# A change to a kernel

A Trainium2 kernel in Tile. Each change is traced through the code before it is run; then its result is given, and at the end why.

## The inputs

From the reference program:

~~~python
D_MODEL = 1024
BATCH = 1
SEQ = 1024
DEPTH = 1
D_SSM = 384
SSM_GROUP = 16
N_SSM_GROUPS = D_SSM // SSM_GROUP
SSM_STATE = 64
POOL_WINDOWS = (2, 4, 8, 16)
N_POOL_GROUPS = len(POOL_WINDOWS)
POOL_GROUP = 64
D_POOL = N_POOL_GROUPS * POOL_GROUP
MAX_WINDOW = max(POOL_WINDOWS)
SGU_HEADS = 6
SGU_HEAD_DIM = 64
D_SGU = SGU_HEADS * SGU_HEAD_DIM
CHUNK = 128
D_MIX = D_SSM + D_POOL + D_SGU
D_IN = D_SSM + D_POOL + 2 * D_SGU
D_FF = ((8 * D_MODEL // 3 + 255) // 256) * 256
EPS = 1e-6
kernel_name = "hybrid_s5_pool_sgu_trunk"
_first_inputs = setup_inputs
_narrow_inputs = setup_inputs
~~~

The reference program's inputs, by name, type and shape:

~~~text
x: float32 [1, 1024, 1024]
g_mix: float32 [1, 1024]
w_in: float32 [1, 1024, 1408]
A_re: float32 [1, 24, 64]
A_im: float32 [1, 24, 64]
log_dt: float32 [1, 24]
B_re: float32 [1, 24, 64, 16]
B_im: float32 [1, 24, 64, 16]
C_re: float32 [1, 24, 16, 64]
C_im: float32 [1, 24, 16, 64]
D_skip: float32 [1, 384]
w_glu: float32 [1, 384, 384]
b_glu: float32 [1, 384]
w_pool: float32 [1, 4, 64, 64]
pool_scale: float32 [1, 256]
sgu_ln_g: float32 [1, 384]
sgu_ln_b: float32 [1, 384]
w_spatial: float32 [1, 6, 128, 128]
b_spatial: float32 [1, 6, 128]
w_out: float32 [1, 1024, 1024]
g_ffn: float32 [1, 1024]
w_gate: float32 [1, 1024, 2816]
w_up: float32 [1, 1024, 2816]
w_down: float32 [1, 2816, 1024]
g_final: float32 [1024]
~~~

## The kernel

This version passes the check below. Parts that the changes do not touch are left out, as marked.

~~~python
import math
from contextlib import ExitStack
import numpy as np
import concourse.bass as bass
import concourse.tile as tile
from concourse import mybir
from concourse._compat import with_exitstack
F32 = mybir.dt.float32
F32R = mybir.dt.float32r
I32 = mybir.dt.int32
AF = mybir.ActivationFunctionType
ALU = mybir.AluOpType
PSUM = bass.MemoryType.PSUM
P = 128
D = 1024
NT = 1024
KD = D // P
DFF = 2816
NF = DFF // P
D_SSM = 384
G = 24
CH = 16
NS = 64
L = 8
EPS = 1e-6
WINDOWS = (2, 4, 8, 16)
NCW, NCR, NCC, NDO, NDR = (int(v) for v in '0,1,6,9,24'.split(","))
N4, N5, NSB, NWO = (int(v) for v in '11,9,4,6'.split(","))
SEQ = '0v1woBu2uuup'
SEQ2 = 'aVYqYYAGb'
KA = [int(c) for c in '567']
KB = [k for k in (3, 4, 0, 1, 2, 5, 6, 7) if k not in KA]
ENG = dict(e.split(":") for e in 'sq:0,wq:001,tc:101,ts:010,m1:101,m2:001,ps:01010,vl:100,ln:0,wl:0,wo:0,vq:000,vv:111,vs:000,t1:0000,t2:0110,T2:0010,T3:0010,T4:0000,gs:1111,fl:0001,cq:0,pw:1,gz:0001,rs:0000,dg:0,am:00,fg:1001,fa:0011'.split(","))
NVT = 2
NWARM = 11
NTAIL = 4
@with_exitstack
def trunk(ctx: ExitStack, tc: tile.TileContext, A, O):
    nc = tc.nc
    V, S, GP, PE, SY = nc.vector, nc.scalar, nc.gpsimd, nc.tensor, nc.sync
    mult, add, sub = ALU.mult, ALU.add, ALU.subtract
    def en(key, i=0, default="0"):
        v = ENG.get(key, default)
        return GP if v[i % len(v)] == "1" else V
    def behind(first, *later):
        for i in later:
            tc.add_manual_dep(i.ins, first.ins.name, mybir.DependencyInfo(mybir.DependencyClass.NoSync, mybir.DependencyReason.DATA), reason="order")
    const = ctx.enter_context(tc.tile_pool(name="const", bufs=1))
    dram = ctx.enter_context(tc.tile_pool(name="dram", bufs=1, space=bass.MemoryType.DRAM))
    sc4, scK, scR = ExitStack(), ExitStack(), ExitStack()
    kst = scK.enter_context(tc.tile_pool(name="kst", bufs=1, side="right"))
    bigp = sc4.enter_context(tc.tile_pool(name="bigp", bufs=1))
    s4 = sc4.enter_context(tc.tile_pool(name="s4", bufs=N4))
    s5 = sc4.enter_context(tc.tile_pool(name="s5", bufs=N5))
    x1d = dram.tile([P, 8, 2, 512], F32, name="x1d")
    actd = dram.tile([NF // 2, 7, P, 512], F32, name="actd")
    td = dram.tile([NF // 2, 4, P, 512], F32, name="td")
    def slot(shape, dt, name):
        return s4.tile(shape, dt, tag="s4", name=name)
    def slot5(shape, dt, name):
        return s5.tile(shape, dt, tag="s5", name=name)
    ident = const.tile([P, P], F32, tag="ident", name="ident")
    ones = const.tile([P, P], F32, tag="ones", name="ones")
    pcol = const.tile([P, 32], F32, tag="pcol", name="pcol")
    ssm = kst.tile([P, 3, G], F32, tag="ssm", name="ssm")
    S.dma_start(pcol, A["pcol"])
    GP.memset(ones, 1.0)
    warm = const.tile([P, 1], F32, tag="warm", name="warm")
# ... lines 69 to 71 left out
    def rsqrt(dst, src, shape, pool, eng):
        bits = pool.tile(shape, I32, tag="rs_i", name="rs_i", bufs=2)
        t = pool.tile(shape, F32, tag="rs_t", name="rs_t", bufs=2)
        vh = pool.tile(shape, F32, tag="rs_v", name="rs_v", bufs=2)
        V.tensor_scalar(bits, src.bitcast(I32), -0.5, float(0x5F3759DF), mult, add)
        eng.tensor_scalar(vh, src, -0.5, None, mult)
        y = bits.bitcast(F32)
        for it in range(3):
            eng.tensor_tensor(t, y, y, mult)
            eng.tensor_tensor(t, t, vh, mult)
            o = dst if it == 2 else y
            eng.scalar_tensor_tensor(o, t, 1.5, y, add, mult)
    def inv_rms(dst, ss, pool, rest=None, e=V):
        bits = pool.tile([P, 1], I32, tag="ir_i", name="ir_i", bufs=3)
        t = pool.tile([P, 1], F32, tag="ir_t", name="ir_t", bufs=3)
        vh = pool.tile([P, 1], F32, tag="ir_v", name="ir_v", bufs=3)
# ... lines 88 to 97 left out
    def sm(name, dt=F32):
        return kst.tile([P, G], dt, tag="sm_" + name, name="sm_" + name)
# ... lines 100 to 117 left out
    def sincos(sn, cs, th, e):
        k, r, z, h, m, n, t, u = (sm(x) for x in ("sk", "sr", "sz", "sh", "smm", "snn", "st", "su"))
        RND = 12582912.0
# ... lines 121 to 152 left out
    pw = kst.tile([P, 2, 9, G], F32, tag="pw", name="pw")
    pw_r, pw_i = pw[:, 0], pw[:, 1]
    pw_is = kst.tile([P, 8, G], F32, tag="pw_is", name="pw_is")
    mag8 = sm("mag8")
    f_re, f_ims = sm("fre"), sm("fims")
    ecs = kst.tile([P, 8, 2, G], F32, tag="ecs", name="ecs")
    ec, es = ecs[:, :, 0], ecs[:, :, 1]
    def ssm_params():
# ... lines 161 to 188 left out
        t4, u4 = (kst.tile([P, 2, 4, G], F32, tag="pt_" + x, name="pt_" + x) for x in "tu")
# ... lines 190 to 206 left out
    def csquare(e, z, o):
        sq, d = (kst.tile([P, 2, G], F32, tag="q_" + x, name="q_" + x) for x in "sd")
# ... lines 209 to 220 left out
    def state_in(i):
# ... lines 222 to 224 left out
        def bb(t):
            return t[:, gs].unsqueeze(2).to_broadcast([P, G8, L, CH])
        def bw(t):
            return t[:, 0:8, gs].rearrange("p t g -> p g t").unsqueeze(3).to_broadcast([P, G8, L, CH])
# ... lines 229 to 231 left out
        for q in range(2):
            pw = py(f"wtr{i}{q}")
            for g in range(4):
                PE.transpose(pw[:, g * P:(g + 1) * P], wp[:, q * 4 + g].rearrange("p s c -> p (s c)"), ident)
            S.copy(w[:, q * 4:q * 4 + 4], pw.rearrange("p (g m) -> p g m", g=4))
        return w
# ... lines 238 to 258 left out
    xhl = [bigp.tile([P, 2, KD // 2, NT], F32R, tag=f"big{i}", name=f"xhl{i}") for i in range(2)]
    def xs(hl, k, c):
        return xhl[k // 4][:, hl, k % 4, c]
    psA = ExitStack()
    ps = psA.enter_context(tc.tile_pool(name="ps", bufs=1, space=PSUM))
    def pm(name, shape=(P, 512)):
        return ps.tile(list(shape), F32, tag="pm", name=name, bufs=4)
    def py(name, shape=(P, 512)):
        return ps.tile(list(shape), F32, tag="py", name=name, bufs=2)
    def px(name, shape=(P, 512)):
        return ps.tile(list(shape), F32, tag="px", name=name, bufs=2)
    scA = ExitStack()
    scV, scO = ExitStack(), ExitStack()
    pv = scV.enter_context(tc.tile_pool(name="pv", bufs=1))
    pa = scA.enter_context(tc.tile_pool(name="pa", bufs=1, side="right"))
    def mm3(out, lh, ll, rh, rl, start, stop, more=False):
        PE.matmul(out, lh, rh, start=start, stop=False, skip_group_check=more)
        PE.matmul(out, lh, rl, start=False, stop=False, skip_group_check=more)
        return PE.matmul(out, ll, rh, start=False, stop=stop, skip_group_check=more)
    def load_w(k, c0, n, e, eh=S):
        raw = pa.tile([P, 384], F32, tag="wraw", name=f"wraw{c0}_{k}", bufs=3)
        SY.dma_start(raw[:, :n], A["w_in"][k * P:(k + 1) * P, c0:c0 + n])
        w = pa.tile([P, 2, 384], F32R, tag="w3", name=f"w{c0}_{k}", bufs=8)
        (S.copy if eh is S else eh.tensor_copy)(w[:, 0, :n], raw[:, :n])
        e.tensor_tensor(w[:, 1, :n], raw[:, :n], w[:, 0, :n], sub)
        return w
    wm = py("warm")
    for i in range(NWARM):
        PE.matmul(wm[:, 0:P], ones, ones, start=True, stop=True)
    zap = [(pm if i < 4 else px)(f"za{i}") for i in range(6)]
    sqs = slot([P, NT], F32, "sqs")
    par = slot5([P, 2, G, CH], F32, "parB")
    btmp = slot5([P, 2, G, CH], F32, "btmp")
    for k in range(KD):
# ... lines 293 to 297 left out
        if k == 0:
            S.dma_start(ssm, A["ssm"])
            S.dma_start(ident, A["ident"])
            S.dma_start(par, A["sB"][:, 0:2])
        for c in halves:
# ... lines 303 to 311 left out
        for m in range(3):
            for h in range(2):
                ms, hs = slice(m * P, (m + 1) * P), slice(h * 512, (h + 1) * 512)
                mm3(zap[m * 2 + h], w[:, 0, ms], w[:, 1, ms], xs(0, k, hs), xs(1, k, hs), k == 0, k == KD - 1)
    zdram = dram.tile([D_SSM, 8, P], F32, name="zdram")
    zf = [slot([P, 8, P], F32, f"zf{m}") for m in range(3)]
    def zhalf(m, h):
        return zf[m].rearrange("p s j -> p j s")[:, h * 64:(h + 1) * 64]
    with tc.high_priority():
        for i in range(6):
            S.copy(zhalf(i // 2, i % 2), zap[i].rearrange("p (j s) -> p j s", s=8))
        pq = py("ssq", (P, 8))
        for n in range(8):
            PE.matmul(pq[:, n:n + 1], sqs[:, n * P:(n + 1) * P], ones[:, 0:1], start=True, stop=True)
        rstd = kst.tile([P, 8], F32, tag="rstd", name="rstd")
        msq = kst.tile([P, 8], F32, tag="msq", name="msq")
        V.tensor_scalar(msq, pq, 1.0 / D, EPS, mult, add)
        rsqrt(rstd, msq, [P, 8], const, V)
        dg = slot([P, 8, P], F32, "dg")
        V.tensor_tensor(dg, ident.unsqueeze(1).to_broadcast([P, 8, P]), rstd.unsqueeze(2).to_broadcast([P, 8, P]), mult)
        rsb = slot([P, NT], F32, "rsb")
        spread = []
        for hb in range(2):
            pr = py(f"rsb{hb}")
            for n in range(4):
                spread.append(PE.matmul(pr[:, n * P:(n + 1) * P], ones, dg[:, hb * 4 + n], start=True, stop=True))
            S.copy(rsb[:, hb * 512:(hb + 1) * 512], pr)
        for m in range(3):
# ... lines 340 to 345 left out
    bq = kst.tile([P, 2, G, CH], F32, tag="bq", name="bq")
    def bcc(a):
        return a.unsqueeze(2).to_broadcast([P, G, CH])
# ... lines 349 to 355 left out
    def load_u(i, slot5=slot5):
        u = slot5([P, G8, P], F32, f"u{i}")
        for s in range(8):
            src = zdram[i * P:(i + 1) * P, s].rearrange("(g c) j -> c g j", c=CH)
            (SY if s % 2 else S).dma_start(u[(7 - s) * CH:(8 - s) * CH], src)
        return u
    wsr = slot([P, 6, P], F32, "wsr")
    msk = pa.tile([P, P], F32, tag="msk", name="msk")
# ... lines 364 to 369 left out
    def swap(dst, src):
        SY.dma_start(dst[0:64], src[64:128])
        S.dma_start(dst[64:128], src[0:64])
    def scan_block(i):
# ... lines 374 to 379 left out
        for q in range(2):
            pxx = py(f"x{i}{q}")
            for g in range(4):
                gl = q * 4 + g
                PE.matmul(pxx[:, g * P:(g + 1) * P], w[:, gl], u[:, gl], start=True, stop=True)
            S.copy(h[:, q * 4:q * 4 + 4, 1:], pxx.rearrange("p (g m) -> p g m", g=4)[:, :, 0:P - 1])
        swap(hs, h)
# ... lines 387 to 398 left out
    def yt(k, h):
        if (k, h) not in yT:
            yT[k, h] = slot([P, 2, 512], F32R, f"yT{k}_{h}")
        return yT[k, h]
    def z_b():
        wb = [load_w(k, 384, 256, en('wl', k, '1')) for k in range(KD)]
        for m in range(2):
            ub.append(slot([P, NT], F32, f"ub{m}"))
            for h in range(2):
                pz = pm(f"zb{m}{h}")
                for k in range(KD):
                    ms, hs = slice(m * P, (m + 1) * P), slice(h * 512, (h + 1) * 512)
                    mm3(pz, wb[k][:, 0, ms], wb[k][:, 1, ms], xs(0, k, hs), xs(1, k, hs), k == 0, k == KD - 1)
                V.tensor_tensor(ub[m][:, hs], pz, rsb[:, hs], mult)
    wpr = pa.tile([P, 2, P], F32, tag="wpr", name="wpr")
    wph = kst.tile([P, 2, 2, P], F32R, tag="wph", name="wph")
    pinv = kst.tile([P, 2, 16], F32, tag="pinv", name="pinv")
# ... lines 416 to 419 left out
    def shifted_sum(e, dst, src, d, p0):
        e.tensor_tensor(dst[p0:, d:], src[p0:, d:], src[p0:, 0:NT - d], add)
        V.tensor_copy(dst[p0:, 0:d], src[p0:, 0:d])
    def pool_mix(m):
# ... lines 424 to 434 left out
        for h in range(2):
# ... lines 436 to 438 left out
            GP.tensor_tensor(phl[:, 1], w2[:, hs], phl[:, 0], sub)
            pz = px(f"pl{m}{h}")
            mm3(pz, wph[:, 0, m], wph[:, 1, m], phl[:, 0], phl[:, 1], True, True)
            y = yt(3 + m, h)
            S.mul(y[:, 0], pz, pscale[:, m:m + 1])
            V.scalar_tensor_tensor(y[:, 1], pz, pscale[:, m:m + 1], y[:, 0], mult, sub)
    lngb = pv.tile([P, 2, 384], F32, tag="lngb", name="lngb")
    S.dma_start(lngb, A["lngb"])
    st6 = kst.tile([P, 8, 6], F32, tag="st6", name="st6")
    mv = kst.tile([P, 8, 2], F32, tag="mv", name="mv")
    lrs = kst.tile([P, 8], F32, tag="lrs", name="lrs")
    wv, wu, mx = [], [], []
    def z_v(b):
# ... lines 452 to 454 left out
        vt = pv.tile([P, 4, 384], F32, tag="vt", name=f"vt{b}", bufs=NVT)
        for n in range(4 * b, 4 * b + 4):
            pz = pm(f"zv{n}")
            c = slice(n * P, (n + 1) * P)
            for k in range(KD):
                last = mm3(pz[:, 0:384], xs(0, k, c), xs(1, k, c), wv[k][:, 0], wv[k][:, 1], k == 0, k == KD - 1)
            if n == 0:
                behind(last, *spread)
            v = vt[:, n % 4]
            S.activation(v, pz[:, 0:384], AF.Gelu_apprx_tanh, scale=rstd[:, n:n + 1])
# ... lines 465 to 479 left out
        for h in range(6):
            pz = px(f"sp{h}{b}")
            c = slice((h % 2) * 64, (h % 2) * 64 + 64)
            mm3(pz[:, 0:256], wsh[:, h], wsl[:, h], vhl[h // 2][:, 0, :, c], vhl[h // 2][:, 1, :, c], True, True)
            S.activation(mx[h // 2][:, bs, c], pz[:, 0:256].rearrange("p (n d) -> p n d", n=4), AF.Identity, bias=bsp[:, h:h + 1])
    def z_u(n):
        if not wu:
            wu.extend(load_w(k, 640, 384, en('wl', k, '1')) for k in range(KD))
        pz = pm(f"zu{n}")
        c = slice(n * P, (n + 1) * P)
        for k in range(KD):
            mm3(pz[:, 0:384], xs(0, k, c), xs(1, k, c), wu[k][:, 0], wu[k][:, 1], k == 0, k == KD - 1)
        gu = pa.tile([P, 384], F32, tag="gu", name=f"gu{n}", bufs=2)
        S.activation(gu, pz[:, 0:384], AF.Gelu_apprx_tanh, scale=rstd[:, n:n + 1])
        pt = px(f"yc{n}", (P, 384))
        for i in range(3):
            V.tensor_tensor(gu[:, i * P:(i + 1) * P], gu[:, i * P:(i + 1) * P], mx[i][:, n], mult)
            PE.transpose(pt[:, i * P:(i + 1) * P], gu[:, i * P:(i + 1) * P], ident)
        h, c = n // 4, slice((n % 4) * P, (n % 4) * P + P)
        for i in range(3):
            y = yt(5 + i, h)
            S.copy(y[:, 0, c], pt[:, i * P:(i + 1) * P])
            V.tensor_tensor(y[:, 1, c], pt[:, i * P:(i + 1) * P], y[:, 0, c], sub)
    nwo = nwt = 0
    def wo_tile(name):
        nonlocal nwt
        nwt += 1
        return (po if (nwt - 1) % 6 < 3 else pb).tile([P, 2, 512], F32R, tag="wo", name=name, bufs=3)
    def load_wo(k, h):
        nonlocal nwo
        nwo += 1
        if nwo <= 3:
            raw = slot5([P, 2, 512], F32, f"oraw{k}_{h}")[:, 0]
        else:
            raw = pb.tile([P, 512], F32, tag="oraw", name=f"oraw{k}_{h}", bufs=2)
        SY.dma_start(raw, A["w_out"][k * P:(k + 1) * P, h * 512:(h + 1) * 512])
        w = wo_tile(f"wo{k}_{h}")
        S.copy(w[:, 0], raw)
        en('wo', k).tensor_tensor(w[:, 1], raw, w[:, 0], sub)
        return w
    un = 0
    for st in SEQ:
# ... lines 522 to 525 left out
        elif st in "vw":
            z_v("vw".index(st))
            if st == "w":
                scV.close()
                po = scO.enter_context(tc.tile_pool(name="po", bufs=1, reuse_waits="tile"))
# ... lines 531 to 540 left out
    pb = scB.enter_context(tc.tile_pool(name="pb", bufs=1, reuse_waits="tile"))
    sb = scB.enter_context(tc.tile_pool(name="sb", bufs=NSB, reuse_waits="tile"))
    def slotb(shape, dt, name):
        return sb.tile(shape, dt, tag="sb", name=name)
    x1 = {}
    def x1v(n, h):
        return x1[n][:, h]
    def out_tile(ks, w, h, n, first):
        pz = pm(f"wo{h}{n}{int(first)}")
        c = slice((n % 4) * P, (n % 4) * P + P)
        for q, k in enumerate(ks):
            y = yt(k, n // 4)
            mm3(pz, y[:, 0, c], y[:, 1, c], w[k][:, 0], w[k][:, 1], q == 0, q == len(ks) - 1)
        V.tensor_tensor(x1v(n, h), pz, x1v(n, h), add)
    def out_part_a(ks, h):
        w = {k: load_wo(k, h) for k in ks} if h else wa0
        for n in range(8):
            if h == 0:
                x1[n] = slot5([P, 2, 512], F32, f"x1_{n}")
                SY.dma_start(x1[n], A["xtok"][:, n].rearrange("p (h d) -> p h d", h=2))
            out_tile(ks, w, h, n, True)
    def out_part_b(ks, after):
        for h in range(2):
            w = {k: load_wo(k, h) for k in ks}
            for n in range(8):
                out_tile(ks, w, h, n, False)
                after(n, h)
    parc = slotb([P, 2, G, CH], F32, "parC")
    dsk = slotb([CH, G, CH], F32, "dsk")
    S.dma_start(parc, A["sB"][:, 2:4])
    S.dma_start(dsk, A["dskip"])
    bigS = bigp.tile([P, 8192], F32, tag="big0", name="bigS")
    vv = bigS[:, 0:3456].rearrange("p (g t c) -> p g t c", g=G, t=9)
    tt = bigS[:, 3456:6528].rearrange("p (g m) -> p g m", g=G)
    vq = bigS[:, 6528:6528 + 1152].rearrange("p (g t c) -> p g t c", g=G8, t=9)
    kall = bigS[0:CH, 6528:6528 + 1536].rearrange("p (g m) -> p g m", g=G // 2)
    def s5_weights():
        GP.tensor_scalar(parc[:, 0], parc[:, 0], sgn, -1.0, mult, mult)
        for i in range(3):
            gs = slice(i * G8, (i + 1) * G8)
            def bc(t):
                return t[:, gs].unsqueeze(2).to_broadcast([P, G8, 9, CH])
            def bw(t):
                return t[:, :, gs].rearrange("p t g -> p g t").unsqueeze(3).to_broadcast([P, G8, 9, CH])
            en('vv', i, '1').tensor_tensor(vv[:, gs], bc(parc[:, 0]), bw(pw_r), mult)
            en('vq', i).tensor_tensor(vq, bc(parc[:, 1]), bw(pw_i), mult)
            en('vs', i).tensor_tensor(vv[:, gs], vv[:, gs], vq, sub)
        GP.memset(tt, 0.0)
        GP.tensor_tensor(dsk, dsk, ident[0:CH, 0:CH].unsqueeze(1).to_broadcast([CH, G, CH]), mult)
        for hf in range(2):
            for q in range(3):
                pk = py(f"k{hf}{q}")
                for g in range(4):
                    gg = hf * 12 + q * 4 + g
                    PE.matmul(pk[0:CH, g * P:(g + 1) * P], bq[:, 0, gg], vv[:, gg, 0:8].rearrange("p t c -> p (t c)"), start=True, stop=True)
                S.copy(kall[:, q * 4:q * 4 + 4], pk[0:CH].rearrange("p (g m) -> p g m", g=4))
            GP.tensor_tensor(kall[:, :, 0:CH], kall[:, :, 0:CH], dsk[:, hf * 12:hf * 12 + 12], add)
            for s in range(8):
                (SY if s % 2 else S).dma_start(tt[(7 - s) * CH:(8 - s) * CH, hf * 12:hf * 12 + 12, s * CH:], kall[:, :, 0:P - s * CH])
    gT = bigp.tile([P, 3, 2, NT], F32R, tag="big1", name="gT")
    def s5_out(i):
        u = load_u(i, slotb)
        yg = slotb([P, 8, P], F32, f"yg{i}")
        for q in range(2):
            pyy = py(f"y{i}{q}")
            for g in range(4):
                g8 = q * 4 + g
                gg = i * G8 + g8
                o = pyy[:, g * P:(g + 1) * P]
                PE.matmul(o, u[:, g8], tt[:, gg], start=True, stop=False)
                PE.matmul(o, hs_[i][:, g8], vv[:, gg, 1:9].rearrange("p t c -> p (t c)"), start=False, stop=True)
            ov = yg.rearrange("p s (g c) -> p g s c", c=CH)[:, q * 4:q * 4 + 4]
            S.activation(ov, pyy.rearrange("p (g s c) -> p g s c", g=4, s=8), AF.Gelu_apprx_tanh)
        for q in range(2):
            pt = px(f"gt{i}{q}")
            for s in range(4):
                PE.transpose(pt[:, s * P:(s + 1) * P], yg[:, q * 4 + s], ident)
            pv = pt.rearrange("p (s j) -> p s j", s=4)
            hv = gT[:, i, 0].rearrange("p (j s) -> p s j", s=8)[:, q * 4:q * 4 + 4]
            lv = gT[:, i, 1].rearrange("p (j s) -> p s j", s=8)[:, q * 4:q * 4 + 4]
            S.copy(hv, pv)
            V.tensor_tensor(lv, pv, hv, sub)
    def glu():
        wg = []
        for k in range(3):
            raw = pb.tile([P, 512], F32, tag="oraw", name=f"graw{k}", bufs=2)
            SY.dma_start(raw[:, 0:384], A["w_glu"][k * P:(k + 1) * P])
            w = wo_tile(f"wg{k}")
            S.copy(w[:, 0, 0:384], raw[:, 0:384])
            V.tensor_tensor(w[:, 1, 0:384], raw[:, 0:384], w[:, 0, 0:384], sub)
            wg.append(w)
        for h in range(2):
            hs = slice(h * 512, (h + 1) * 512)
            for m in range(3):
                pz = px(f"glu{h}{m}")
                ms = slice(m * P, (m + 1) * P)
                for k in range(3):
                    mm3(pz, wg[k][:, 0, ms], wg[k][:, 1, ms], gT[:, k, 0, hs], gT[:, k, 1, hs], k == 0, k == 2)
                t = slotb([P, 2, 512], F32, f"glt{h}{m}")
                S.activation(t[:, 0], pz, AF.Sigmoid, bias=b_glu[:, m:m + 1])
                GP.tensor_tensor(t[:, 1], gT[:, m, 0, hs], gT[:, m, 1, hs], add)
                V.tensor_tensor(t[:, 0], t[:, 0], t[:, 1], mult)
                y = yt(m, h)
                S.copy(y[:, 0], t[:, 0])
                V.tensor_tensor(y[:, 1], t[:, 0], y[:, 0], sub)
    wd = A["w_down"].rearrange("(p q r) c -> p q r c", q=2, r=P)
    a, b = slice(0, 512), slice(512, 1024)
    class Rights:
        def __init__(o, k):
            o.p, h = divmod(k, 2)
            o.c, o.n = slice(h * 256, h * 256 + 256), f"{o.p}{h}"
        def load(o, e, first):
            o.r = [tr.tile([P, 2, 256], F32, tag=f"t{q}", name=f"t{q}_{o.n}") for q in range(2)]
            o.x = tr.tile([P, 256], F32, tag="x", name=f"tx_{o.n}")
            for q, r in enumerate(o.r):
                i = e.dma_start(r, wd[o.p, q].rearrange("r (q c) -> r q c", q=2)[:, :, o.c])
                if first is not None:
                    behind(first, i)
        def sums(o, first):
            r0, r1 = o.r
            behind(first, V.tensor_tensor(o.x, r0[:, 1], r1[:, 1], add))
            behind(first, V.tensor_tensor(r0[:, 1], r0[:, 1], r0[:, 0], add))
            V.tensor_tensor(r1[:, 1], r1[:, 1], r0[:, 1], add)
            V.tensor_tensor(r1[:, 0], r1[:, 0], r1[:, 1], add)
        def store(o, e, first):
            r0, r1 = o.r
            for d, t in ((td[o.p, 2, :, o.c], o.x), (td[o.p, 3, :, o.c], r0[:, 1]), (td[o.p, 0:2, :, o.c].rearrange("q r c -> r q c"), r1)):
                i = e.dma_start(d, t)
                if first is not None:
                    behind(first, i)
    yi = 0
    for st in SEQ2:
        if st == "V":
            s5_weights()
        elif st == "Y":
            s5_out(yi)
            yi += 1
        elif st in "aA":
            out_part_a(KA, "aA".index(st))
        elif st in "pq":
            pool_mix("pq".index(st))
        elif st == "G":
            glu()
    bb = [bigp.tile([P, 2, 4, NT], F32R, tag=f"big{1 - i}", name=f"bb{i}") for i in range(2)]
    vec = const
    gffn = []
    def ffn_norm(n, h):
        if (n, h) == (0, 0):
            gffn.append(slot([P, 2, 512], F32, "gffn"))
            S.dma_start(gffn[0], A["g_ffn"])
            g0.load()
            g1.load()
        for q in range(2):
            S.activation(jk, x1[n][:, h, q * 256:q * 256 + 256], AF.Square, accum_out=ssf[:, q, h, n:n + 1])
        SY.dma_start(x1d[:, n, h], x1[n][:, h])
        if not h:
            if n in (3, 4):
                (g0, g1)[n - 3].prep("A1")
            elif n in (5, 6):
                (g0, g1)[n - 5].diffs()
        elif n % 2:
            ffn_pair(n - 1)
    def turned(name, q, blocks):
        pt = (py if q % 2 else px)(name)
        for i, t in enumerate(blocks):
            PE.transpose(pt[:, i * P:(i + 1) * P], t, ident)
        return pt
    def into_bb(name, h, t, c):
        pt = turned(name, h, [t[:, q * P:(q + 1) * P] for q in range(4)]).rearrange("p (k t) -> p k t", k=4)
        S.copy(bb[h][:, 0, :, c], pt)
        V.tensor_tensor(bb[h][:, 1, :, c], pt, bb[h][:, 0, :, c], sub)
    def ffn_pair(n):
        ms, r = (crx.tile([P, 2], F32, tag=f"p{x}2", name=f"p{x}2_{n}", bufs=2) for x in "mr")
        m4 = crx.tile([P, 2, 2], F32, tag="pm4", name=f"pm4_{n}", bufs=2)
        V.tensor_tensor(m4, ssf[:, 0, :, n:n + 2], ssf[:, 1, :, n:n + 2], add)
        V.tensor_tensor(ms, m4[:, 0], m4[:, 1], add)
        V.tensor_scalar(ms, ms, 1.0 / D, EPS, mult, add)
        rsqrt(r, ms, [P, 2], const, V)
        for j in (n, n + 1):
            V.scalar_tensor_tensor(x1[j], x1[j], r[:, j - n:j - n + 1], gffn[0], mult, mult)
        for j in (n, n + 1):
            c = slice(j * P, (j + 1) * P)
            if n < 4:
                into_bb(f"h2t{j}0", 0, x1[j][:, 0], c)
                into_bb(f"h2t{j}1", 1, x1[j][:, 1], c)
                continue
            lo, hi = x1[j - 4], x1[j]
            V.tensor_tensor(lo[:, 0], hi[:, 0], lo[:, 0], sub)
            V.tensor_tensor(hi[:, 0], hi[:, 1], hi[:, 0], sub)
            into_bb(f"h2t{j}1", 1, hi[:, 1], c)
            into_bb(f"h2t{j}0", 0, lo[:, 0], c)
        if n >= 4:
            for j in (n, n + 1):
                V.tensor_tensor(x1[j][:, 1], x1[j][:, 1], x1[j - 4][:, 0], sub)
                V.tensor_tensor(x1[j - 4][:, 1], x1[j - 4][:, 1], x1[j][:, 1], sub)
    scK.close()
    crx = scR.enter_context(tc.tile_pool(name="crx", bufs=4, side="right", reuse_waits="tile"))
    jk = crx.tile([P, 256], mybir.dt.bfloat16, tag="jk", name="jk", bufs=1)
    ssf = crx.tile([P, 2, 2, 8], F32, tag="ssf", name="ssf", bufs=1)
    def split(src, n, name, slot5):
        hi, lo = (slot5([P, NT], F32R, x + name)[:, 0:n] for x in "hl")
        S.copy(hi, src)
        V.tensor_tensor(lo, src, hi, sub)
        return hi, lo
    class Half:
        def __init__(o, p, j, late, gate=None):
            o.p, o.j, o.P, o.w, o.late, o.gate = p, j, {}, {}, late, gate
            o.n = f"{p}{j}"
            o.raw = o.s3 = False
        def load(o):
            o.r = [crx.tile([P, NT], F32, tag="r", name=f"r{q}{o.n}") for q in range(2)]
            for q in (0, 1):
                o.ld = SY.dma_start(o.r[q], A["w_gu"][2 * o.p + q, :, o.j])
        def split(o, src, wn):
            if o.p == 0 and wn + o.n in ("S100", "S101", "S400"):
                hl = ct.tile([P, NT], F32R, tag="t", name=wn + o.n)
            else:
                hl = slot5([P, NT], F32R, wn + o.n)
            hi, lo = hl[:, 0:512], hl[:, 512:]
            S.copy(hi, src)
            V.tensor_tensor(lo, src, hi, sub)
            o.w[wn] = hi, lo
        def prep(o, wn):
            r1, r2 = o.r
            a, b = slice(0, 512), slice(512, 1024)
            if wn == "A1":
                h, l = split(r1, NT, "a" + o.n, slot5 if o.p else slotb)
                o.w["A11"], o.w["A12"] = (h[:, a], l[:, a]), (h[:, b], l[:, b])
                return
            o.diffs()
            if not o.raw:
                o.raw = True
                o.s2 = tr.tile([P, 512], F32, tag="s2", name=f"s2{o.n}", bufs=2)
                V.tensor_tensor(o.s2, r2[:, b], r1[:, a], sub)
                V.tensor_tensor(r1[:, b], r1[:, b], o.s2, sub)
            if wn == "S1":
                V.tensor_tensor(r2[:, a], r2[:, a], r2[:, b], add)
            o.split(dict(S1=r2[:, a], S2=o.s2, S3=r1[:, a], S4=r1[:, b], A22=r2[:, b])[wn], wn)
        def diffs(o):
            if not o.s3:
                o.s3 = True
                r1, r2 = o.r
                a = slice(0, 512)
                V.tensor_tensor(r1[:, a], r1[:, a], r2[:, a], sub)
        def prod(o, i, wn, bn):
            bank = {2: "Z", 7: "Y", 4: "Y", 6: "Y" if o.late else "X"}.get(i, "X")
            first = bank not in o.P
            if first:
                o.P[bank] = ((px if o.j else py) if bank == ("Y" if o.p else "Z") else pm)(f"{bank}{o.n}")
            pz = o.P[bank]
            h, l = o.w[wn]
            for kt in range(4):
                ks = slice(kt * P, (kt + 1) * P)
                rh, rl = b_op(bn, kt)
                mm3(pz, h[:, ks], l[:, ks], rh, rl, first and kt == 0, kt == 3, bank in "XY")
            return pz
        def fin(o, q, s):
            t = o.c[q][:, s]
            if o.j == 0:
                S.activation(t, t, AF.Silu)
            else:
                g = o.gate.c[q][:, s]
                if q:
                    V.scalar_tensor_tensor(g, g, -1.0, t, mult, mult)
                else:
                    V.tensor_tensor(g, g, t, mult)
        def sum(o, q, s, pz):
            t = o.c[q][:, s]
            o.last = V.tensor_tensor(t, pz, t, add)
            o.fin(q, s)
        def step(o, i):
            a, b = slice(0, 512), slice(512, 1024)
            pz = o.prod(i, *{1: ("A11", "B11"), 2: ("A12", "B21"), 5: ("S1", "T1"), 6: ("S2", "T2"), 7: ("S3", "T3"), 4: ("A22", "T4"), 3: ("S4", "B22")}[i])
            if i == 1:
                o.c = [cc.tile([P, NT], F32, tag="c", name=f"c{q}{o.n}") for q in range(2)]
            c1, c2 = o.c
            if o.late:
                if i == 1:
                    S.copy(c2[:, a], pz)
                elif i == 2:
                    o.last = V.tensor_tensor(c1[:, a], pz, c2[:, a], add)
                    o.fin(0, a)
                elif i == 5:
                    S.copy(c2[:, b], pz)
                elif i in (6, 3):
                    if o.raw == "both":
                        o.sum(0, b, pz)
                    else:
                        S.copy(c1[:, b], pz)
                        o.raw = "both"
                else:
                    o.sum(1, b if i == 7 else a, pz)
            elif i in (1, 6, 7):
                S.copy({1: c1[:, a], 6: c2[:, a], 7: c2[:, b]}[i], pz)
            elif i in (2, 5, 4):
                o.sum(*{2: (0, a), 5: (1, b), 4: (1, a)}[i], pz)
            elif o.j == 0:
                S.activation(c1[:, b], pz, AF.Silu)
            else:
                g = o.gate.c[0][:, b]
                o.last = V.tensor_tensor(g, pz, g, mult)
    g0 = Half(0, 0, True)
    g1 = Half(0, 1, True, g0)
    out_part_b(KB, ffn_norm)
    scB.close()
    scO.close()
    scC = ExitStack()
    scC.push(scR)
    ct = scC.enter_context(tc.tile_pool(name="ct", bufs=3, reuse_waits="tile"))
    cc = scC.enter_context(tc.tile_pool(name="cc", bufs=NCC, reuse_waits="tile"))
    tr = scC.enter_context(tc.tile_pool(name="tr", bufs=1, reuse_waits="tile"))
    tt_ = {}
    def b_op(name, kt):
        if name == "B11":
            return bb[0][:, 0, kt, 0:512], bb[0][:, 1, kt, 0:512]
        if name == "T1":
            return bb[0][:, 0, kt, 512:], bb[0][:, 1, kt, 512:]
        if name == "B21":
            return bb[1][:, 0, kt, 0:512], bb[1][:, 1, kt, 0:512]
        if name == "B22":
            return bb[1][:, 0, kt, 512:], bb[1][:, 1, kt, 512:]
        t = tt_[name, kt]
        return t[:, 0], t[:, 1]
    ntt = 0
    def t_slot(name):
        nonlocal ntt
        ntt += 1
        return slot([P, 2, 512], F32R, name) if ntt <= N4 else ct.tile([P, 2, 512], F32R, tag="t", name=name)
    def t_ops():
        for name, base, h in (("T2", 4, 1), ("T4", 0, 1), ("T3", 4, 0)):
            for kt in range(4):
                pt = turned(f"{name}{kt}", kt, [x1[base + i][:, h, kt * P:(kt + 1) * P] for i in range(4)])
                e = t_slot(f"{name}_{kt}")
                tt_[name, kt] = e
                S.copy(e[:, 0], pt)
                V.tensor_tensor(e[:, 1], pt, e[:, 0], sub)
    def lefts(p, g, u):
        a, b = slice(0, 512), slice(512, 1024)
        c1, c2, d1, d2 = *g.c, *u.c
        V.tensor_tensor(d1[:, b], c1[:, a], c1[:, b], add)
        V.tensor_tensor(c1[:, b], c1[:, b], c2[:, b], add)
        V.tensor_tensor(d1[:, a], c1[:, a], c1[:, b], add)
        V.tensor_tensor(d2[:, a], d1[:, a], c2[:, a], add)
        e = GP if p == NF // 2 - 1 else S
        for q, t in ((0, c1), (2, c2), (4, d1)):
            e.dma_start(actd[p, q:q + 2].rearrange("q r c -> r q c"), t.rearrange("r (q c) -> r q c", q=2))
        e.dma_start(actd[p, 6], d2[:, a])
    NH = NF
    E = NH - 2
    H = [g0, g1]
    for k in range(2, NH):
        H.append(Half(*divmod(k, 2), k >= E, H[k - 1] if k % 2 else None))
    R = [Rights(k) for k in range(NH)]
    seq = [(k, i) for k in (0, 1) for i in (1, 2)] + [(k, i) for i in (5, 3, 6, 7, 4) for k in (0, 1)]
    seq += [(k, i) for k in range(2, E) for i in (1, 2, 6, 7, 5, 4, 3)]
    seq += [(k, i) for k in (E, E + 1) for i in (1, 2, 5)] + [(k, i) for i in (6, 7, 4, 3) for k in (E, E + 1)]
    use = {1: "A1", 2: "A1", 5: "S1", 6: "S2", 7: "S3", 4: "A22", 3: "S4"}
    preps = []
    for k, i in seq:
        if (k, use[i]) not in preps:
            preps.append((k, use[i]))
    lastuse = {(k, use[i]): (k, i) for k, i in seq}
    own = [(0, "A1"), (1, "A1"), (0, "S1"), (1, "S1"), (0, "S4")]
    places = [lastuse[kw] for kw in preps if kw not in own for _ in range(2 if kw[1] == "A1" else 1)]
    done, at, made = set(), 0, {0: 0, 1: 0}
    ld = None
    def ahead():
        nonlocal at, ld
        while preps:
            k, w = preps[0]
            n = 0 if (k, w) in own else 2 if w == "A1" else 1
            if n and at and "T" not in done:
                return
            if any(q >= N5 and places[q - N5] not in done for q in range(at, at + n)):
                return
            preps.pop(0)
            at += n
            if w != "A1" or k > 1:
                H[k].prep(w)
            made[k] = made.get(k, 0) + 1
            if made[k] == 6 and k + 2 < NH:
                H[k + 2].load()
                ld = H[k + 2].ld
    def middle(k):
        q, first = (SY, ld) if k < E else (GP, None)
        if k:
            R[k - 1].sums(H[k - 1].last)
            R[k - 1].store(q, first)
        R[k].load(q, first)
        if k > 1 and k % 2 == 0:
            lefts(k // 2 - 1, H[k - 2], H[k - 1])
    ld = H[1].ld
    ahead()
    for k, i in seq:
        H[k].step(i)
        done.add((k, i))
        if (k, i) == (1, 2):
            t_ops()
            done.add("T")
        ahead()
        if i == (5 if k >= E else 6):
            middle(k)
    lefts(NF // 2 - 1, H[E], H[E + 1])
    R[NH - 1].sums(H[E + 1].last)
    R[NH - 1].store(GP, None)
    psA.close()
    scC.close()
    sc4.close()
    def dpool(name, bufs):
        return ctx.enter_context(tc.tile_pool(name=name, bufs=bufs, reuse_waits="tile"))
    dr, do, dm = dpool("dr", 1), dpool("do", 9), dpool("dm", 1)
    pd = ctx.enter_context(tc.tile_pool(name="pd", bufs=8, space=PSUM, reuse_waits="tile"))
    cs = {}
    for i in range(2):
        for h in range(2):
            cs[i, h] = dm.tile([P, 4, 512], F32, tag=f"c{i}{h}", name=f"c{i}{h}")
    uu = [dm.tile([P, 2, 512], F32, tag=f"uu{n}", name=f"uu{n}") for n in range(4)]
    junk = dm.tile([P, 512], F32, tag="junk", name="junk")
    gfin = dm.tile([P, 2, 512], F32, tag="gfin", name="gfin")
    fss = vec.tile([P, 8, 2], F32, tag="fss", name="fss")
    LEFT = {1: 0, 5: 1, 2: 2, 4: 3, 6: 4, 7: 5, 3: 6}
    def right(i, p):
        if i in (1, 2, 3):
            return wd[p, int(i > 1), :, b if i == 3 else a]
        return td[p, {4: 0, 6: 1, 7: 2, 5: 3}[i]]
    def ops(i, p):
        t = early.pop((i, p))
        tv = t.rearrange("p (q c) -> p q c", q=2)
        h, l = (do.tile([P, 2, 512], F32R, tag="o", name=f"o{y}{i}_{p}") for y in "hl")
        S.copy(h, tv)
        V.tensor_tensor(l, tv, h, sub)
        return [(h[:, q], l[:, q]) for q in range(2)]
    def square(c, ss):
        S.activation(junk, c, AF.Square, accum_out=ss)
    def final_lo():
        ms, r = (vec.tile([P, 4], F32, tag=f"f{x}4", name=f"f{x}4") for x in "mr")
        V.tensor_tensor(ms, fss[:, 0:4, 0], fss[:, 0:4, 1], add)
        V.tensor_scalar(ms, ms, 1.0 / D, EPS, mult, add)
        rsqrt(r, ms, [P, 4], vec, V)
        for n in range(4):
            o, rn = uu[n], r[:, n:n + 1]
            for h in range(2):
                if ENG.get("fl", "0011")[n] == "1":
                    S.activation(o[:, h], cs[0, h][:, n], AF.Copy, scale=rn)
                    GP.tensor_tensor(o[:, h], o[:, h], gfin[:, h], mult)
                else:
                    V.scalar_tensor_tensor(o[:, h], cs[0, h][:, n], rn, gfin[:, h], mult, mult)
            (SY if n % 2 else S).dma_start(O["out"][:, n], o)
    def final_hi(n):
        o = uu[n]
        r = vec.tile([P, 1], F32, tag="rr", name=f"fr{n}", bufs=3)
        if en('fg', n, '1111') is GP:
            GP.tensor_tensor(o[:, 0], cs[1, 0][:, n], gfin[:, 0], mult)
        inv_rms(r, fss[:, 4 + n, 0:1], vec, fss[:, 4 + n, 1:2], en('fh', n, '0000'))
        S.activation(o[:, 1], cs[1, 1][:, n], AF.Copy, scale=r)
        if n == 3:
            S.dma_start(O["out"][:, 4 + n, 512:], o[:, 1])
        if en('fg', n, '1111') is GP:
            if en('fa', n, '0000') is GP:
                S.activation(o[:, 0], o[:, 0], AF.Copy, scale=r)
            else:
                V.tensor_scalar(o[:, 0], o[:, 0], r, None, mult)
        else:
            V.scalar_tensor_tensor(o[:, 0], cs[1, 0][:, n], r, gfin[:, 0], mult, mult)
        if n == 3:
            SY.dma_start(O["out"][:, 4 + n, 0:512], o[:, 0])
        else:
            SY.dma_start(O["out"][:, 4 + n], o.rearrange("p h d -> p (h d)"))
    SLOTS = (15, 14, 13, 12, 11, 10, 9, 8, 26, 22, 19, 18, 25, 21, 17, 16, 24, 23, 20, 7, 6, 5, 4, 3, 2, 1, 0)
    ORDER = (1, 2, 5, 6, 3, 7, 4)
    NP = NF // 2
    todo = [(i, p) for i in ORDER for p in range(NP)]
    early = {}
    place = {SLOTS[m]: ip for m, ip in enumerate(todo[:len(SLOTS)])}
    for v in range(len(SLOTS)):
        i, p = place[v]
        early[i, p] = dr.tile([P, NT], F32, tag=f"r{v}", name=f"d{i}_{p}")
    for m, (i, p) in enumerate(todo):
        if m >= len(SLOTS):
            early[i, p] = dr.tile([P, NT], F32, tag=f"r{SLOTS[m % len(SLOTS)]}", name=f"d{i}_{p}")
        SY.dma_start(early[i, p][:, a], actd[p, LEFT[i]])
        t = SY.dma_start(early[i, p][:, b], right(i, p))
        for r, h in {11: ((0, 0),), 24: ((0, 1), (1, 1)), 36: ((1, 0),)}.get(m, ()):
            behind(t, SY.dma_start(cs[r, h], x1d[:, 4 * r:4 * r + 4, h]))
        if m == 40:
            SY.dma_start(gfin, A["g_final"])
    def acc(c, x, op=add):
        V.tensor_tensor(c, c, x, op)
    def evac(i, n, pz):
        c11, c12, c21, c22, s = cs[0, 0][:, n], cs[0, 1][:, n], cs[1, 0][:, n], cs[1, 1][:, n], uu[n][:, 0]
        if i == 1:
            S.copy(s, pz)
            acc(c11, pz)
        elif i == 2:
            acc(c11, pz, sub)
            square(c11, fss[:, n, 0:1])
        elif i == 5:
            acc(c12, pz, sub)
            acc(c22, pz)
        elif i == 6:
            acc(s, pz, sub)
            acc(c12, s, sub)
        elif i == 3:
            acc(c12, pz, sub)
            square(c12, fss[:, n, 1:2])
        elif i == 7:
            acc(s, pz)
            acc(c22, s)
            acc(c21, s, sub)
            square(c22, fss[:, 4 + n, 1:2])
            GP.tensor_scalar(fss[:, 4 + n, 1:2], fss[:, 4 + n, 1:2], D * EPS, None, add)
            GP.tensor_tensor(c22, c22, gfin[:, 1], mult)
        else:
            acc(c21, pz, sub)
            square(c21, fss[:, 4 + n, 0:1])
            final_hi(n)
    for i in ORDER:
        pz = [pd.tile([P, 512], F32, tag="pd", name=f"q{i}{n}") for n in range(4)]
        tail = NTAIL if i == ORDER[-1] else 1
        order = [(q, n) for q in range(NP - tail) for n in range(4)]
        order += [(q, n) for n in range(4) for q in range(NP - tail, NP)]
        op = {}
        for q, n in order:
            if q not in op:
                op[q] = ops(i, q)
            if tail > 1 and q == NP - tail and n == 0:
                for m in range(1, tail):
                    op[q + m] = ops(i, q + m)
                final_lo()
            l, r = op[q]
            c = slice(n * P, (n + 1) * P)
            mm3(pz[n], l[0][:, c], l[1][:, c], r[0], r[1], q == 0, q == NP - 1)
            if q == NP - 1:
                evac(i, n, pz[n])
def layout(i):
    f = np.float32
    a = {}
    x = np.asarray(i["x"], f)[0]
    a["xT"] = x.reshape(NT, KD, P).transpose(2, 1, 0)
    a["xtok"] = x.reshape(8, P, D).transpose(1, 0, 2)
    a["w_in"] = i["w_in"][0]
# ... lines 1082 to 1091 left out
    a["mask"] = np.triu(np.ones((P, P), f))
    a["ident"] = np.eye(P, dtype=f)
    pc = np.zeros((P, 32), f)
    pc[:, 0:8] = i["g_mix"][0].reshape(KD, P).T
# ... lines 1096 to 1109 left out
    are, aim = i["A_re"][0].T, i["A_im"][0].T
# ... lines 1111 to 1117 left out
def unlayout(o):
    return np.ascontiguousarray(np.asarray(o).transpose(1, 0, 2).reshape(1, NT, D))
def kernel(**inputs):
    import concourse.bacc as _bacc
    from concourse.bass_utils import run_bass_kernel_spmd as _run
    nc = _bacc.Bacc("TRN2", target_bir_lowering=False, num_devices=1)
    arrays = layout({k: np.asarray(v) for k, v in inputs.items()})
    A = {k: nc.dram_tensor(f"in_{k}", v.shape, mybir.dt.from_np(v.dtype), kind="ExternalInput").ap() for k, v in arrays.items()}
    O = {"out": nc.dram_tensor("out_0_dram", (P, 8, D), F32, kind="ExternalOutput").ap()}
    with tile.TileContext(nc, schedule_with_timeline_sim=True) as tc:
        trunk(tc, A, O)
    r = _run(nc, [{f"in_{k}": v for k, v in arrays.items()}], core_ids=[0])
    return unlayout(r.results[0]["out_0_dram"])
~~~

## The check

Each version is built for the chip and then run in the instruction-level simulator with its race detector on. The run must end, and the outputs must be finite and agree with the reference within bounds. A version can fail by a data race, a semaphore race, a deadlock, NaN or inf, wrong values, a read of memory that it has not written, or a refusal by the build. The simulator fills memory that was never written with NaN and refuses most reads of bytes that still belong to an earlier tile. Tile gives a tile its slot at its first write; tiles of one tag take their slots in the order in which the code first writes them, while other ready work may be reordered; a deadlock over slots is found when the kernel is built.

## Change 1, to the kernel above

~~~diff
--- before.py
+++ after.py
@@ -683,7 +683,7 @@
             glu()
     bb = [bigp.tile([P, 2, 4, NT], F32R, tag=f"big{1 - i}", name=f"bb{i}") for i in range(2)]
     vec = const
-    gffn = []
+    gffn, turns = [], []
     def ffn_norm(n, h):
         if (n, h) == (0, 0):
             gffn.append(slot([P, 2, 512], F32, "gffn"))
@@ -703,7 +703,7 @@
     def turned(name, q, blocks):
         pt = (py if q % 2 else px)(name)
         for i, t in enumerate(blocks):
-            PE.transpose(pt[:, i * P:(i + 1) * P], t, ident)
+            turns.append(PE.transpose(pt[:, i * P:(i + 1) * P], t, ident))
         return pt
     def into_bb(name, h, t, c):
         pt = turned(name, h, [t[:, q * P:(q + 1) * P] for q in range(4)]).rearrange("p (k t) -> p k t", k=4)
@@ -786,13 +786,13 @@
             bank = {2: "Z", 7: "Y", 4: "Y", 6: "Y" if o.late else "X"}.get(i, "X")
             first = bank not in o.P
             if first:
-                o.P[bank] = ((px if o.j else py) if bank == ("Y" if o.p else "Z") else pm)(f"{bank}{o.n}")
+                o.P[bank] = (px if o.j else py)(f"y{o.n}") if bank == "Y" else pm(f"{bank}{o.n}")
             pz = o.P[bank]
             h, l = o.w[wn]
             for kt in range(4):
                 ks = slice(kt * P, (kt + 1) * P)
                 rh, rl = b_op(bn, kt)
-                mm3(pz, h[:, ks], l[:, ks], rh, rl, first and kt == 0, kt == 3, bank in "XY")
+                o.mm = mm3(pz, h[:, ks], l[:, ks], rh, rl, first and kt == 0, kt == 3, bank in "XY")
             return pz
         def fin(o, q, s):
             t = o.c[q][:, s]
@@ -934,8 +934,13 @@
     for k, i in seq:
         H[k].step(i)
         done.add((k, i))
+        if (k, i) == (0, 2):
+            zlast = H[0].mm
         if (k, i) == (1, 2):
+            assert len(turns) == 64
+            behind(zlast, *turns[48:64])
             t_ops()
+            behind(H[1].mm, *turns[64:80])
             done.add("T")
         ahead()
         if i == (5 if k >= E else 6):
~~~

### Trace

**Step 1. Hunks.**
- `gffn, turns = [], []` adds a Python list.
- `turns.append(PE.transpose(...))` records each transpose made by `turned`, in tags `py` and `px`. Operands are unchanged.
- `o.P[bank] = (px if o.j else py)(f"y{o.n}") if bank == "Y" else pm(...)`: for pair p=0, bank Z moves from py/px to pm, and bank Y from pm to py/px.
- `o.mm = mm3(...)` keeps the last matmul of a product.
- In the main loop, `zlast` is the last matmul of (0,2). An assert counts 64 turns. `turns[48:64]` go behind `zlast`, and `turns[64:80]` behind the last matmul of (1,2).

**Step 2. Who is in `turns`?** `turned` is called from `into_bb` and `t_ops` only. `elif n % 2: ffn_pair(n - 1)` fires at h=1 for n=1, 3, 5, 7, so `ffn_pair` runs with 0, 2, 4, 6. Each handles two j, each j calls `into_bb` twice, and each `turned` makes 4 transposes: 16 per pair, 64 in all. The assert holds. Entries 48..63 belong to `ffn_pair(6)`, j=6 and 7. `t_ops` then appends 48 more. Entries 64..79 are T2, kt 0..3, four each. The slices are full.

**Step 3. Direction of the edges.** `behind(first, *later)` calls `add_manual_dep(i.ins, first.ins.name, ...)` for each later instruction, so transposes 48..63 come after `zlast`, although they were traced before it. The kernel already uses such a forward edge: `spread` is filled before `z_v(0)`, and `behind(last, *spread)` names a later matmul. Both ends are on PE, and the Trainium skill page on TensorE states that matmuls start and complete in program order, so a NoSync edge is only an order on one queue. No data rides on it.

**Step 4. Does `zlast` need anything from transposes 48..63?** That would be a cycle.
- The left operand is A12, from `g0.prep("A1")`, called at n=3, h=0 into `slotb`. It reads only the loaded `o.r`.
- The right operand is B21, `bb[1][:, 0/1, kt, 0:512]`. Columns 0..511 come from j=0..3, transposes 0..31. j=6 and 7 write `c = slice(j * P, ...)`, columns 768..1023.
- So the elements are disjoint. The write `bb[h][:, 0, :, c]` is strided over k: its flat span runs from 768 to 4095 and encloses the reads at kt=1, 2, 3. A tracker that compared only spans would make `zlast` depend on these copies and close a cycle. One that compares access patterns would not. No printed line settles this for SBUF. The layout of `seq`, with B11 and B21 first, is arranged around the finer reading but does not prove it. This remains an open risk on the builder, not a fault that the code shows.

**Step 5. Does `zlast` need a PSUM slot held by those transposes?** In the old code Z00 came from `py`, and `turned("h2t71", ...)` writes `py` too. Tiles of one tag are first written in code order, so Z00 in py would have had to follow h2t71 and h2t61: the edge would have closed a cycle. With the third hunk Z00 is in `pm`. The pm order is wo140, wo150, wo160, wo170, X00, Z00, X01, Z01. With four buffers, these four need the four wo tiles released by `V.tensor_tensor(x1v(n, h), pz, x1v(n, h), add)`, all upstream of `ffn_pair(6)`. X00 need not be released before Z01. The suspected cycle is closed by `else pm(f"{bank}{o.n}")`.

**Step 6. The second edge.** The (1,2) matmul reads g1's A12, prepared at n=4, h=0, and B21, and writes Z01, the fourth pm slot. It uses no T tile and no `tt_` entry. T2 needs x1[4..7][:, 1] after the last subtractions of `ffn_pair(6)`, hence transposes 48..63 in effect; these are behind (0,2), which is ahead of (1,2). The chain (0,2), turns 48..63, T2 and the chain (1,2), T2 both run one way.

**Step 7. Pools closed between the transposes and `zlast`.** `scB.close()` and `scO.close()` give space to ct, cc and tr, opened with `reuse_waits="tile"`. The first cc write for k=0 is `S.copy(c2[:, a], pz)` in (0,1); it may wait for old tiles of sb, pb or po. It is downstream of X00, not upstream of `zlast`, and Z00 has its own bank. The ct and tr writes of `ahead()` feed S1 and S4, not A1. No path returns to `zlast`.

**Step 8. Bank Y of p=0 in py/px.** g0 and g1 are late, so i=6, 7 and 4 share Y: `bank in "XY"`, and step 6 opens it with start. The trips are (5,0), (5,1), (3,0), (3,1), (6,0), ..., (4,1). `y00` is written in py and `y01` in px after all twelve `t_ops` tiles in code order; each of those is freed by its S.copy and V subtraction. Each tag then holds one open Y and one spare. The next users are p=1's Y in the same tags, as p>0 already had. Each bank holds one accumulation group, so no other `first_mm` clears its bits. The PSUM skill page's zero region, the bank written by `first_mm`, therefore disturbs nothing.

**Step 9. pm afterwards.** X00, Z00, X01, Z01, then X10, Z10 for k=2. X00 is released after (0,3), and Z00 is read by `o.last = V.tensor_tensor(c1[:, a], pz, c2[:, a], add)` in (0,2). Those come earlier than (2,1). The last pair, p=10, already had X and Z in pm and Y in py/px; nothing changes there. Bank count is still 4+2+2.

**Step 10. Names and returned objects.** `y00` repeats the name of a tile in `s5_out`. Is that refused? `rsqrt` already makes `rs_i` repeatedly under one name, so repeats build. `zlast` is set at (0,2), before its use at (1,2). `.ins` of a transpose is new here; whether `PE.transpose` returns its instruction as matmul does is not printed, though both are PE builders.

**Step 11. Values and space.** No SBUF tile is added. The products, signs and evacuations are the same, so results are numerically unchanged. Semaphores for the moved banks are generated from the tile accesses.

**Step 12. Weighing.** The riskiest access is Z00's write and `zlast`'s read of `bb[1]` ahead of the j=6, 7 copies. The slot cycle is closed by moving Z to `pm`, and the data are disjoint by columns 0:512 against 768:1024. What remains is a build-time deadlock if overlap is judged by span. The forecast is a pass, with deadlock as the main alternative.

Verdict before the run: it passes the check (chance of passing: 75 in 100).

### Result

The version passed the check. It also gave the right result on a Trainium2 chip.

## Why change 1 passed

A near version deadlocked:

~~~text
DeadlockException: Deadlock detected!
Tile r010_3333 (needed by I-3335, InstDMACopy from kernel.py::753) is waiting for a slot of tag 'r' of pool 'crx' (bufs=4); all of that tag's slots are held by r000_2566, r001_2570, r100_2567, r101_2571.
If the tiles on a line above must be live at the same time, raise bufs= for their tag or give some of them another tag.
  line 1132, in kernel: with tile.TileContext(nc, schedule_with_timeline_sim=True) as tc:
~~~

From that version to this one:

~~~diff
--- before.py
+++ after.py
@@ -787,5 +787,5 @@
             first = bank not in o.P
             if first:
-                o.P[bank] = ((px if o.j else py) if bank == ("Y" if o.p else "Z") else pm)(f"{bank}{o.n}")
+                o.P[bank] = (px if o.j else py)(f"y{o.n}") if bank == "Y" else pm(f"{bank}{o.n}")
             pz = o.P[bank]
             h, l = o.w[wn]
~~~

The most fragile place is the new edge: `behind(zlast, *turns[48:64])` places the last 16 `ffn_pair` transposes after product (0,2) in the PE queue. So (0,2) must need nothing that comes after them. Its operands are safe: B21 reads columns 0:512 of `bb[1]`, while j=6 and 7 write 768 to 1023. Its bank is safe by `else pm(f"{bank}{o.n}")`: Z00 takes the slot that wo150 leaves.

In the near version Z00 is a `py` tile. Tiles of one tag are first written in code order (the stated rule), so Z00 comes after h2t61 and h2t71, also `py`. Their transposes wait for `zlast`, and `zlast` writes Z00: a cycle.

The message names a later victim, r010, waiting for r000, r001, r100 and r101. Likely link: without those transposes the T operands are never made, the `x1` tiles keep eight of nine s5 slots, g0's and g1's splits stall, and their `r` tiles are not released. The message does not name Z00. With bank Y in `py`/`px` and Z in `pm`, this cycle is absent. The kernel before change 1 had Z in `py`/`px` too; there no edge put the transposes behind `zlast`.

The trace in hindsight. Step 5 decided it: it set out the py cycle, closed it with `else pm(f"{bank}{o.n}")`, and predicted the near version's deadlock. No step that bears on the result is false; step 8 writes its trips as (i, k) where `seq` has (k, i), and step 7 leaves out that the tr tile `s2` also feeds S2. Recounted: 64 turns, 48 from `t_ops`, slices of 16, four pm slots left by wo140 to wo170, and 4+2+2 banks. Step 4's open doubt, overlap judged by span, is settled for the build: no such cycle arose. Step 10's guess that `PE.transpose` returns a usable instruction is settled too, as are the repeated names. The trace did not foresee that the message would name tag `r`.

To carry over. When a manual order puts earlier-traced instructions behind a later one, check that the later one's output tile does not share a tag with tiles those instructions write first. A deadlock message may name a slot far downstream of that cycle.
